# A change to a kernel

A Trainium2 kernel in Tile for eight cores. Each change is traced through the code before it is run; then its result is given, and at the end why.

## The inputs

From the reference program:

~~~python
D_MODEL = 2048
BATCH = 1
SEQ = 512
DEPTH = 1
HEAD_DIM = 128
GDN_HEADS = 8
GDN_WIDTH = GDN_HEADS * HEAD_DIM
GDN_CONV = 4
GDN_CHUNK = 64
MOBA_HEADS = 8
MOBA_WIDTH = MOBA_HEADS * HEAD_DIM
MOBA_BLOCK = 256
MOBA_TOPK = 3
MOBA_QCHUNK = 32
ROPE_THETA = 10000.0
EPS = 1e-6
N_BRANCH = 2
SPLIT_SIZES = [3 * GDN_WIDTH, GDN_WIDTH, GDN_HEADS, GDN_HEADS,
               3 * MOBA_WIDTH, MOBA_WIDTH, N_BRANCH * D_MODEL]
SPLIT_POINTS = [int(s) for s in np.cumsum(SPLIT_SIZES)[:-1]]
IN_COLS = int(sum(SPLIT_SIZES))
kernel_name = "hybrid_gdn_moba_gated_merge"
_drawn_inputs = setup_float32
def setup_float32(seed: int = 0) -> dict:
    key = jax.random.key(0)
    ks = jax.random.split(key, 14)
    f32 = jnp.float32
    x = jax.random.normal(ks[0], (BATCH, SEQ, D_MODEL), f32)
    norm_w = 1.0 + 0.02 * jax.random.normal(ks[1], (DEPTH, D_MODEL), f32)
    w_in = jax.random.normal(ks[2], (DEPTH, D_MODEL, IN_COLS), f32) * D_MODEL ** -0.5
    gdn_conv_w = jax.random.normal(ks[3], (DEPTH, GDN_CONV, 3 * GDN_WIDTH), f32) * GDN_CONV ** -0.5
    gdn_a_log = jnp.log(jax.random.uniform(ks[4], (DEPTH, GDN_HEADS), f32, 1.0, 16.0))
    dt = jnp.exp(jax.random.uniform(ks[5], (DEPTH, GDN_HEADS), f32, np.log(1e-3), np.log(1e-1)))
    gdn_dt_bias = dt + jnp.log(-jnp.expm1(-dt))
    gdn_norm_w = 1.0 + 0.02 * jax.random.normal(ks[6], (DEPTH, HEAD_DIM), f32)
    moba_q_norm_w = 1.0 + 0.02 * jax.random.normal(ks[7], (DEPTH, HEAD_DIM), f32)
    moba_k_norm_w = 1.0 + 0.02 * jax.random.normal(ks[8], (DEPTH, HEAD_DIM), f32)
    w_out_gdn = jax.random.normal(ks[9], (DEPTH, GDN_WIDTH, D_MODEL), f32) * GDN_WIDTH ** -0.5
    w_out_moba = jax.random.normal(ks[10], (DEPTH, MOBA_WIDTH, D_MODEL), f32) * MOBA_WIDTH ** -0.5
    w_o = jax.random.normal(ks[11], (DEPTH, D_MODEL, D_MODEL), f32) * D_MODEL ** -0.5
    return {"x": x, "norm_w": norm_w, "w_in": w_in, "gdn_conv_w": gdn_conv_w,
            "gdn_a_log": gdn_a_log, "gdn_dt_bias": gdn_dt_bias, "gdn_norm_w": gdn_norm_w,
            "moba_q_norm_w": moba_q_norm_w, "moba_k_norm_w": moba_k_norm_w,
            "w_out_gdn": w_out_gdn, "w_out_moba": w_out_moba, "w_o": w_o}
def setup_float32(seed=0):
    import zlib
    import numpy as np
    out = dict(_drawn_inputs(seed))
    spreads = {}
    factors = {'norm_w': 5.157, 'gdn_norm_w': 8.0, 'moba_q_norm_w': 8.0, 'moba_k_norm_w': 8.0}
    for name, (base, spread) in spreads.items():
        noise = np.random.default_rng([zlib.crc32(name.encode()), seed]).standard_normal(out[name].shape)
        drawn = base * np.exp(spread * noise) if base else spread * noise
        out[name] = __import__('jax').numpy.asarray(drawn.astype(out[name].dtype))
    for name, factor in factors.items():
        out[name] = (out[name] * factor).astype(out[name].dtype)
    return out
def setup_inputs():
    return {k: jnp.asarray(v).astype(jnp.bfloat16) for k, v in setup_float32(0).items()}
~~~

## The kernel

This version passes the check below. Lines that stand in the diff are not repeated here, as marked.

~~~python
import numpy as np
import ml_dtypes
import concourse.bass as bass
from concourse import mybir
BF = mybir.dt.bfloat16
F32 = mybir.dt.float32
F32R = mybir.dt.float32r
ACT = mybir.ActivationFunctionType
OP = mybir.AluOpType
EPS = 1e-6
T = 512
C_GQ, C_GK, C_GV, C_GZ, C_GB = 0, 1024, 2048, 3072, 4096
# ... lines 13 to 19 stand in the diff
    upper = i[:, None] <= i[None, :]
# ... lines 21 to 27 stand in the diff
        bj, bi = i[:, None] // s, i[None, :] // s
        lm[:, n, :] = np.where((bi == bj + 1) & (bi % 2 == 1), -1.0, 0.0)
    t["lmask"] = lm.astype(bf)
    t["eye"] = np.eye(128, dtype=np.float32).astype(bf)
    t["cmask"] = np.where(i[None, :] <= i[:, None], 0.0, -1e30).astype(bf)
    inv = 10000.0 ** (-np.arange(0, 128, 2, dtype=np.float64) / 128)
    ang = inv[:, None] * np.arange(T, dtype=np.float64)[None, :]
    c, s = np.cos(ang), np.sin(ang)
    t["cos"] = np.concatenate([c, c], 0).astype(np.float32)
    t["sin"] = np.concatenate([s, -s], 0).astype(np.float32)
    sel = np.zeros((8, 128, 2), np.float32)
    for r in range(8):
        for g in range(4):
            sel[r, 32 * g + r, 0] = 1.0
            sel[r, 32 * g + 8 + r, 1] = 1.0
    t["sel"] = sel
    return t
def kernel(tc, ins, outs):
    nc = tc.nc
    out = outs[0][0]
    x, w = ins["x"][0], ins["w_in"][0]
    pid = nc.sync.partition_id()
    tab = {k: nc.inline_tensor(v, name="tb_" + k) for k, v in _tables().items()}
    V, S, G, PE = nc.vector, nc.scalar, nc.gpsimd, nc.tensor
    with tc.tile_pool(name="sb", bufs=1) as sb, \
         tc.tile_pool(name="tmp", bufs=1) as tmp, \
         tc.tile_pool(name="tmp2", bufs=2) as tmp2, \
         tc.tile_pool(name="wp", bufs=6) as wp, \
         tc.tile_pool(name="pj", bufs=2, space=bass.MemoryType.PSUM) as pj, \
         tc.tile_pool(name="pg", bufs=4, space=bass.MemoryType.PSUM) as pg, \
         tc.tile_pool(name="pm", bufs=2, space=bass.MemoryType.PSUM) as pm:
        def st(name, shape, dt=BF):
            return sb.tile(shape, dt, name=name)
        ea = st("ea", [128, 8, T])
# ... lines 62 to 101 stand in the diff
            load_w(t[:, 8:16, :], (8, 16), col, 128)
# ... lines 103 to 116 stand in the diff
        nc.sync.dma_start(out=adt[:, 0:1], in_=ins["gdn_a_log"][0:1, bass.ds(pid, 1)].partition_broadcast(128))
# ... lines 118 to 124 stand in the diff
        wmk = wtile("wmk", C_MK)
        cos = st("cos", [128, T], F32)
        nc.sync.dma_start(out=cos[:], in_=tab["cos"][:, :])
        sin = st("sin", [128, T], F32)
        nc.sync.dma_start(out=sin[:], in_=tab["sin"][:, :])
        wmq = wtile("wmq", C_MQ)
        wmv = wtile("wmv", C_MV)
        cmask = st("cmask", [128, 128])
        nc.sync.dma_start(out=cmask[:], in_=tab["cmask"][:, :])
        wgz = wtile("wgz", C_GZ)
        wmz = wtile("wmz", C_MZ)
        wg2 = []
        for i in range(2):
            t = wt_(f"wg2{i}")[:].rearrange("p (k c) -> p k c", c=256)
            load_w(t, (8 * i, 8 * i + 8), C_GM, 256)
            wg2.append(t)
        def colslab(name, src):
            t = wt_(name)[:].rearrange("p (k c) -> p k c", c=256)
            nc.sync.dma_start(out=t, in_=src[:, bass.ds(pid * 256, 256)].rearrange("(k p) c -> p k c", p=128))
            return t
# ... lines 145 to 189 stand in the diff
            return r
        def colsum(sq, pool, tag, weight):
            ps = pool.tile([128, 4], F32, name="cs_ps", tag=tag)
            for a in range(4):
                PE.matmul(ps[:, a:a + 1], sq[:, a * 128:(a + 1) * 128], weight[:], start=True, stop=True)
            return ps
        def rowcast(col, pool, tag):
            ps = pool.tile([128, T], F32, name="rc_ps", tag=tag)
# ... lines 198 to 229 stand in the diff
                V.scalar_tensor_tensor(acc[:], pre[:, 1 + j:1 + j + T], cwT[:, 4 * s + j:4 * s + j + 1], acc[:], op0=OP.mult, op1=OP.add)
            th = tmp.tile([128, T], F32, name="cth")
            S.activation(th[:], acc[:], ACT.Tanh)
            o = st(name + "s", [128, T])
            V.scalar_tensor_tensor(o[:], th[:], 1.0, acc[:], op0=OP.add, op1=OP.mult)
            return o
        def sumsq(sv):
            sq = tmp2.tile([128, T], BF, name="sq")
# ... lines 238 to 263 stand in the diff
        PE.matmul(cc_ps[:, 0:4], cumu[:], g[:], start=True, stop=True)
        PE.matmul(cc_ps[:, 4:8], chunk1[:], g[:], start=True, stop=True)
        ncum = st("ncum", [128, 4], F32)
        V.tensor_scalar(ncum[:], cc_ps[:, 0:4], -1.0, None, op0=OP.mult)
        ecum = st("ecum", [128, 4], F32)
        S.activation(ecum[:], cc_ps[:, 0:4], ACT.Exp)
        ekd = st("ekd", [128, 4], F32)
        V.tensor_tensor(ekd[:], cc_ps[:, 4:8], ncum[:], op=OP.add)
        S.activation(ekd[:], ekd[:], ACT.Exp)
        cr_ps = pg.tile([128, 4, 128], F32, name="cr_ps", tag="pg")
        for p in range(4):
            PE.matmul(cr_ps[:, p, :], g[:, p:p + 1].to_broadcast([128, 128]), cumu[:], start=True, stop=True)
        ecrow = st("ecrow", [128, T], F32)
        S.activation(ecrow[:], cr_ps[:].rearrange("p a t -> p (a t)"), ACT.Exp)
        cm = st("cm", [128, 4, 128], F32)
        V.tensor_tensor(cm[:], cr_ps[:], dmask[:].unsqueeze(1).to_broadcast([128, 4, 128]), op=OP.add)
# ... lines 280 to 293 stand in the diff
        qeps = st("qeps", [128, 4], F32)
        V.tensor_scalar(qeps[:], qs_ps[:], EPS, 128.0 * EPS, op0=OP.add, op1=OP.mult)
        beta = st("beta", [128, 4], F32)
        V.tensor_scalar(beta[:], bcol[:], 0.5, 0.5, op0=OP.mult, op1=OP.add)
        brk = st("brk", [128, 4], F32)
        V.tensor_tensor(brk[:], beta[:], rk[:], op=OP.mult)
        nbrk = st("nbrk", [128, 4], F32)
        V.tensor_scalar(nbrk[:], brk[:], -1.0, None, op0=OP.mult)
        brk2 = st("brk2", [128, 4], F32)
        V.tensor_tensor(brk2[:], brk[:], rk[:], op=OP.mult)
        V.tensor_tensor(ekd[:], ekd[:], rk[:], op=OP.mult)
        kk_ps = pg.tile([128, 4, 128], F32, name="kk_ps", tag="pg")
        qk_ps = pg.tile([128, 4, 128], F32, name="qk_ps", tag="pg")
        for p in range(4):
            sl = slice(p * 128, (p + 1) * 128)
            PE.matmul(kk_ps[:, p, :], kT[:, sl], kT[:, sl], start=True, stop=True)
        AT = st("AT", [128, 4, 128])
        for p in range(4):
            V.scalar_tensor_tensor(AT[:, p, :], kk_ps[:, p, :], brk2[:, p:p + 1], DT[:, p, :], op0=OP.mult, op1=OP.mult)
        for p in range(4):
            sl = slice(p * 128, (p + 1) * 128)
            PE.matmul(qk_ps[:, p, :], kT[:, sl], qT[:, sl], start=True, stop=True)
        QDT = st("QDT", [128, 4, 128])
        for p in range(4):
            V.scalar_tensor_tensor(QDT[:, p, :], qk_ps[:, p, :], rk[:, p:p + 1], DT[:, p, :], op0=OP.mult, op1=OP.mult)
        qdec = st("qdec", [128, T])
        G.tensor_tensor(qdec[:], qT[:], ecrow[:], op=OP.mult)
        CT = []
        for n in range(len(LEVELS)):
            c = st(f"CT{n}", [128, 4, 128])
            (V if n < 2 else G).tensor_tensor(c[:], AT[:], lmask[:, n, :].unsqueeze(1).to_broadcast([128, 4, 128]), op=OP.mult)
            CT.append(c)
        eye2 = eye[:].unsqueeze(1).to_broadcast([128, 2, 128])
        XTs, Xs = [], []
        for hp in range(2):
            bsl = slice(2 * hp, 2 * hp + 2)
            XT = tmp2.tile([128, 2, 128], BF, name=f"XT{hp}")
            V.tensor_tensor(XT[:], CT[0][:, bsl, :], eye2, op=OP.add)
            X_ps = pg.tile([128, 2, 128], BF, name="X_ps0", tag="pg")
            for q in range(2):
                PE.transpose(X_ps[:, q, :], XT[:, q, :], eye[:])
            X = tmp2.tile([128, 2, 128], BF, name=f"X{hp}")
            S.copy(X[:], X_ps[:])
            XTs.append(XT)
            Xs.append(X)
        for n in range(1, len(LEVELS)):
            last = n == len(LEVELS) - 1
            for hp in range(2):
                X, XT = Xs[hp], XTs[hp]
                W_ps = pg.tile([128, 2, 128], F32, name="W_ps", tag="pg")
                for q in range(2):
                    PE.matmul(W_ps[:, q, :], CT[n][:, 2 * hp + q, :], X[:, q, :], start=True, stop=True)
                Vt = tmp2.tile([128, 2, 128], BF, name=f"Vt{hp}")
                V.tensor_tensor(Vt[:], W_ps[:], eye2, op=OP.add)
                XX = pg.tile([128, 2, 2, 128], F32, name="XX_ps", tag="pg")
                for q in range(2):
                    PE.matmul(XX[:, 0, q, :], Vt[:, q, :], XT[:, q, :], start=True, stop=True)
                if not last:
                    for q in range(2):
                        PE.matmul(XX[:, 1, q, :], XT[:, q, :], Vt[:, q, :], start=True, stop=True)
                    X = tmp2.tile([128, 2, 128], BF, name=f"X{hp}")
                    S.copy(X[:], XX[:, 1])
                    Xs[hp] = X
                XT = tmp2.tile([128, 2, 128], BF, name=f"XT{hp}")
                V.tensor_copy(XT[:], XX[:, 0])
                XTs[hp] = XT
        ps = project(wgv, "psgv")
        vT = conv_silu(ps, 2, "gv")
        rhs = st("rhs", [128, 4, 256])
        kd = st("kd", [128, 4, 128])
        kt_ps = pg.tile([128, 4, 128], BF, name="kt_ps", tag="pg")
        for p in range(4):
            PE.transpose(kt_ps[:, p, :], kT[:, p * 128:(p + 1) * 128], eye[:])
        V.tensor_tensor(rhs[:, :, 128:256], kt_ps[:], ecum[:].unsqueeze(2).to_broadcast([128, 4, 128]), op=OP.mult)
        V.tensor_tensor(kd[:], kt_ps[:], ekd[:].unsqueeze(2).to_broadcast([128, 4, 128]), op=OP.mult)
        vt_ps = pg.tile([128, 4, 128], BF, name="vtk_ps", tag="pg")
        for p in range(4):
            PE.transpose(vt_ps[:, p, :], vT[:, p * 128:(p + 1) * 128], eye[:])
        V.tensor_tensor(rhs[:, :, 0:128], vt_ps[:], rkinv[:].unsqueeze(2).to_broadcast([128, 4, 128]), op=OP.mult)
        u = st("u", [128, 4, 128])
        wn = st("wn", [128, 4, 128])
        for hp in range(2):
            uw_ps = pg.tile([128, 2, 256], F32, name="uw_ps", tag="pg")
            for q in range(2):
                PE.matmul(uw_ps[:, q, :], XTs[hp][:, q, :], rhs[:, 2 * hp + q, :], start=True, stop=True)
            bsl = slice(2 * hp, 2 * hp + 2)
            V.tensor_tensor(wn[:, bsl, :], uw_ps[:, :, 128:256], nbrk[:, bsl].unsqueeze(2).to_broadcast([128, 2, 128]), op=OP.mult)
            V.tensor_tensor(u[:, bsl, :], uw_ps[:, :, 0:128], brk[:, bsl].unsqueeze(2).to_broadcast([128, 2, 128]), op=OP.mult)
        MT = st("MT", [128, 4, 128])
        M_ps = pg.tile([128, 4, 128], F32, name="M_ps", tag="pg")
        for p in range(1, 3):
            PE.matmul(M_ps[:, p, :], wn[:, p, :], kd[:, p, :], start=True, stop=True)
        S.copy(MT[:, 1:3, :], M_ps[:, 1:3, :])
        Z_ps = pg.tile([128, 4, 128], F32, name="Z_ps", tag="pg")
        for p in range(4):
            PE.matmul(Z_ps[:, p, :], wn[:, p, :], QDT[:, p, :], start=True, stop=True)
        ZT = st("ZT", [128, T])
        V.tensor_tensor(ZT[:], Z_ps[:].rearrange("p a t -> p (a t)"), qdec[:], op=OP.add)
        Ss = [None]
        for c in range(3):
            S_ps = pg.tile([128, 128], F32, name="S_ps", tag="pg")
            PE.matmul(S_ps[:], kd[:, c, :], u[:, c, :], start=True, stop=(c == 0))
            if c:
                PE.matmul(S_ps[:], MT[:, c, :], Ss[c][:], start=False, stop=True)
            Sn = st(f"S{c + 1}", [128, 128])
            if c:
                V.scalar_tensor_tensor(Sn[:], Ss[c][:], ecrow[:, c * 128 + 127:c * 128 + 128], S_ps[:], op0=OP.mult, op1=OP.add)
            else:
                V.tensor_copy(Sn[:], S_ps[:])
            Ss.append(Sn)
        o_ps = pg.tile([128, T], F32, name="o_ps", tag="pg")
        for c in range(4):
            csl = slice(c * 128, c * 128 + 128)
            PE.matmul(o_ps[:, csl], u[:, c, :], QDT[:, c, :], start=True, stop=(c == 0))
            if c:
                PE.matmul(o_ps[:, csl], Ss[c][:], ZT[:, csl], start=False, stop=True)
        osq = tmp2.tile([128, T], BF, name="sq")
        S.activation(osq[:], o_ps[:], ACT.Square)
        om_ps = colsum(osq, pg, "pg", onesm)
        fo = st("fo", [128, 4], F32)
        V.tensor_tensor(fo[:], om_ps[:], qeps[:], op=OP.add)
        fo = rsqrt_col(fo, "fo2", F32R)
# ... lines 416 to 430 stand in the diff
            S.activation(sq[:], ps[:], ACT.Square)
            xw = tmp.tile([128, T], F32, name="xw")
# ... lines 433 to 439 stand in the diff
            V.tensor_tensor(t2[64:128, :], xw[0:64, :], sin[0:64, :], op=OP.mult)
            t1 = tmp.tile([128, T], F32, name="t1")
            V.tensor_tensor(t1[:], xw[:], cos[:], op=OP.mult)
            o = st(name, [128, T], F32R)
            if norm_rows:
                V.tensor_tensor(t1[:], t1[:], t2[:], op=OP.add)
                f_ps = rowcast(f, pm, "pm")
                V.tensor_tensor(o[:], t1[:], f_ps[:], op=OP.mult)
            else:
                V.tensor_tensor(o[:], t1[:], t2[:], op=OP.add)
            return o, f
        scale = 128.0 ** -0.5
        mk, _ = qk_rope(wmk, 2, "mk", True)
        mq, fq = qk_rope(wmq, 1, "mq", False)
# ... lines 454 to 463 stand in the diff
            n = 128 * (i + 1)
            s_ps = pm.tile([128, T], F32, name="s_ps", tag="pm")
            PE.matmul(s_ps[:, 0:n], mq[:, i * 128:(i + 1) * 128], mk[:, 0:n], start=True, stop=False)
            PE.matmul(s_ps[:, i * 128:n], eye[:], cmask[:], start=False, stop=True)
            mx = tmp2.tile([128, 1], F32, name="mx")
            V.reduce_max(mx[:], s_ps[:, 0:n], axis=mybir.AxisListType.X)
            nmx = tmp2.tile([128, 1], F32, name="nmx")
            V.scalar_tensor_tensor(nmx[:], mx[:], -1.0, fq[:, i:i + 1], op0=OP.mult, op1=OP.mult)
            pe_ = tmp2.tile([128, T], F32, name="pexp")
            rsum = tmp2.tile([128, 1], F32, name="rsum")
            S.activation(pe_[:, 0:n], s_ps[:, 0:n], ACT.Exp, bias=nmx[:, 0:1], scale=fq[:, i:i + 1], accum_out=rsum[:, 0:1])
            rinv = tmp2.tile([128, 1], F32, name="rinv")
            V.reciprocal(rinv[:], rsum[:])
            pn = tmp2.tile([128, T], BF, name="pn")
            V.tensor_scalar(pn[:, 0:n], pe_[:, 0:n], rinv[:, 0:1], None, op0=OP.mult)
            pt_ps = pm.tile([128, T], BF, name="pt_ps", tag="pm")
            for j in range(i + 1):
                PE.transpose(pt_ps[:, j * 128:(j + 1) * 128], pn[:, j * 128:(j + 1) * 128], eye[:])
            PT = st(f"PT{i}", [128, T])
            S.copy(PT[:, 0:n], pt_ps[:, 0:n])
# ... lines 484 to 490 stand in the diff
        V.scalar_tensor_tensor(og[:], o_ps[:], nvT[:, 0:1], szg[:], op0=OP.mult, op1=OP.mult)
# ... lines 492 to 505 stand in the diff
            ps = pj.tile([128, 2, 256], F32, name="yps", tag="pj")
            for n, (e, wt) in enumerate(((ea, wog), (eb, wom))):
                for r in range(8):
                    PE.matmul(ps[:, n, :], wt[:, r, ct * 128:(ct + 1) * 128], e[:, r, hs], start=(r == 0), stop=(r == 7))
            t = [tmp2.tile([128, 256], F32, name=f"yt{n}") for n in range(2)]
# ... lines 511 to 521 stand in the diff
            gates2(1)
            for h in range(2):
                for ct in range(2):
                    ystage(h, ct)
                    gather(2 + 2 * h + ct, em[h][ct][:], mg[h][ct][:], "R p f -> S p R f")
            for a in range(4):
                ps = pj.tile([128, 256], F32, name="ops", tag="pj")
                tsl = slice((a % 2) * 128, (a % 2) * 128 + 128)
                for n in range(16):
                    j, r = n // 8, n % 8
                    k = 2 * r + j
# ... lines 533 to 537 stand in the diff
~~~

## The check

Each version is built for the chip and then run in the instruction-level simulator with its race detector on. The run must end, and the outputs must be finite and agree with the reference within bounds. A version can fail by a data race, a semaphore race, a deadlock, NaN or inf, wrong values, a read of memory that it has not written, or a refusal by the build. The simulator fills memory that was never written with NaN and refuses most reads of bytes that still belong to an earlier tile. Tile gives a tile its slot at its first write; tiles of one tag take their slots in the order in which the code first writes them, while other ready work may be reordered; a deadlock over slots is found when the kernel is built.

## Change 1, to the kernel above

~~~diff
--- before.py
+++ after.py
@@ -13,7 +13,7 @@
 C_MQ, C_MK, C_MV, C_MZ, C_GG, C_GM = 4112, 5136, 6160, 7184, 8208, 10256
 LEVELS = (1, 2, 4, 8, 16, 32, 64)
 def input_shard_spec():
-    return {}
+    return {"x": (None, ("core_a", "core_b", "hbm"), None)}
 def _tables():
     bf = ml_dtypes.bfloat16
     i = np.arange(128)
@@ -21,7 +21,6 @@
     t = {}
     t["cumu"] = upper.astype(np.float32)
     t["chunk1"] = np.ones((128, 128), np.float32)
-    t["eyef"] = np.eye(128, dtype=np.float32)
     t["dmask"] = np.where(upper, 0.0, -1e30).astype(np.float32)
     lm = np.zeros((128, len(LEVELS), 128), np.float32)
     for n, s in enumerate(LEVELS):
@@ -62,40 +61,23 @@
         eb = st("eb", [128, 8, T])
         em = [[st(f"em{h}{j}", [128, 8, 256]) for j in range(2)] for h in range(2)]
         groups = [list(range(8))]
-        xt = st("xt", [128, 4, 2048])
-        eo = [xt[:, a, :].rearrange("p (r f) -> p r f", r=8) for a in range(4)]
-        hT = st("hT", [128, 16, T])
+        x2 = st("x2", [128, 1024])
+        hTs = [st(f"hT{j}", [128, 8, 256]) for j in range(4)]
         eye = st("eye", [128, 128])
         vecs = st("vecs", [32, 128])
+        for h, q in enumerate((nc.sync, nc.scalar)):
+            q.dma_start(out=x2[h * 64:h * 64 + 64, :], in_=x[:, h * 1024:(h + 1) * 1024])
+        nc.sync.dma_start(out=eye[:], in_=tab["eye"][:, :])
+        nc.scalar.dma_start(out=vecs[0:16, :], in_=ins["norm_w"][0].rearrange("(k p) -> k p", p=128))
+        KS = [(8 * h + 2 * j + c, j, 2 * c + h) for j in range(4) for c in range(2) for h in range(2)]
+        def hk(j, kk, a=None):
+            v = hTs[j][:].rearrange("p r (k t) -> p r k t", k=4)[:, :, kk, :]
+            return v if a is None else v[:, 2 * a:2 * a + 2, :]
         def wt_(name):
             return wp.tile([128, 2048], BF, name=name, tag="w")
-        wg1 = [wt_(f"wg1{i}")[:].rearrange("p (k c) -> p k c", c=256) for i in range(2)]
-        def load_x(c):
-            nc.sync.dma_start(out=xt[:, :, c * 256:(c + 1) * 256],
-                              in_=x[:, c * 256:(c + 1) * 256].rearrange("(a p) d -> p a d", p=128))
         def load_w(t, ks, col, n):
             nc.sync.dma_start(out=t,
                               in_=w[ks[0] * 128:ks[1] * 128, bass.ds(pid * n + col, n)].rearrange("(k p) c -> p k c", p=128))
-        nc.scalar.dma_start(out=eye[:], in_=tab["eye"][:, :])
-        nc.scalar.dma_start(out=vecs[0:16, :], in_=ins["norm_w"][0].rearrange("(k p) -> k p", p=128))
-        load_x(0)
-        load_w(wg1[0][:, 0:4, :], (0, 4), C_GG, 256)
-        load_x(1)
-        load_x(2)
-        load_w(wg1[0][:, 4:8, :], (4, 8), C_GG, 256)
-        load_x(3)
-        nc.scalar.dma_start(out=vecs[28:29, :], in_=ins["gdn_norm_w"][:, :])
-        nc.scalar.dma_start(out=vecs[29:30, :], in_=ins["moba_q_norm_w"][:, :])
-        nc.scalar.dma_start(out=vecs[30:31, :], in_=ins["moba_k_norm_w"][:, :])
-        cwr = ins["gdn_conv_w"][0].rearrange("j (s c) -> j s c", s=3)
-        for s in range(3):
-            nc.sync.dma_start(out=vecs[16 + 4 * s:20 + 4 * s, :], in_=cwr[:, s, bass.ds(pid * 128, 128)])
-        load_x(4)
-        load_w(wg1[1][:, 0:4, :], (8, 12), C_GG, 256)
-        load_x(5)
-        load_x(6)
-        load_w(wg1[1][:, 4:8, :], (12, 16), C_GG, 256)
-        load_x(7)
         def wtile(name, col):
             t = wt_(name)[:].rearrange("p (k c) -> p k c", c=128)
             load_w(t[:, 0:8, :], (0, 8), col, 128)
@@ -103,14 +85,76 @@
             return t
         wab = st("wab", [128, 16, 32])
         G.memset(wab[:], 0.0)
+        wgk = wtile("wgk", C_GK)
+        wg1 = [wt_(f"wg1{i}")[:].rearrange("p (k c) -> p k c", c=256) for i in range(2)]
+        load_w(wg1[0][:, 0:4, :], (0, 4), C_GG, 256)
+        load_w(wg1[0][:, 4:8, :], (4, 8), C_GG, 256)
+        warm = st("warm", [128, T])
+        V.memset(warm[:], 0.0)
+        wact = st("wact", [128, 1], F32)
+        S.activation(wact[:], warm[:, 0:1], ACT.Tanh)
+        mhalf = st("mhalf", [128, 4], F32)
+        G.memset(mhalf[:], -0.5)
+        ones = st("ones", [128, 1])
+        G.memset(ones[:], 1.0)
+        onesm = st("onesm", [128, 1])
+        G.memset(onesm[:], 1.0 / 128.0)
+        wps = pj.tile([128, T], F32, name="wps", tag="pj")
+        for i in range(14):
+            PE.matmul(wps[:], warm[:, 0:128], warm[:], start=True, stop=True)
+        eyer = st("eyer", [128, 128], F32R)
+        V.tensor_copy(eyer[:], eye[:])
+        eyep = st("eyep", [128, 64], F32)
+        V.tensor_tensor(eyep[:], eye[:, 0:64], eye[:, 64:128], op=OP.add)
+        ss = st("ss", [128, 2], F32)
+        junk = st("junk", [128, 2, 512])
+        S.activation(junk[:, 0, :], x2[:, 0:512], ACT.Square, accum_out=ss[:, 0:1])
+        V.scalar_tensor_tensor(junk[:, 1, :], x2[:, 512:1024], 1.0, x2[:, 512:1024], op0=OP.mult, op1=OP.mult, accum_out=ss[:, 1:2])
+        vt_ps = pg.tile([128, 32], BF, name="vt_ps", tag="pg")
+        PE.transpose(vt_ps[:, 0:16], vecs[0:16, :], eye[0:16, 0:16])
+        nwT = st("nwT", [128, 16], F32)
+        V.tensor_copy(nwT[:], vt_ps[:, 0:16])
+        ss_ps = pg.tile([64, 1], F32, name="ss_ps", tag="pg")
+        for i in range(2):
+            PE.matmul(ss_ps[:], eyep[:], ss[:, i:i + 1], start=(i == 0), stop=(i == 1))
+        vx = st("vx", [64, 1], F32)
+        V.tensor_scalar(vx[:], ss_ps[:], 1.0 / 2048.0, EPS, op0=OP.mult, op1=OP.add)
+        rr = st("rr", [64, 1], F32R)
+        G.tensor_tensor(rr[:], vx[:], mhalf[0:64, 0:1], op=OP.pow)
+        tp = pg.tile([128, 8, 128], BF, name="tp", tag="pg")
+        for c in range(8):
+            PE.transpose(tp[:, c, :], x2[:, c * 128:(c + 1) * 128], eye[:])
+        xTn = st("xTn", [128, 8, 2, 64], F32)
+        nwb = nwT[:].rearrange("p (h c) -> p c h", h=2).unsqueeze(3).to_broadcast([128, 8, 2, 64])
+        for i in range(2):
+            V.tensor_tensor(xTn[:, 4 * i:4 * i + 4], tp[:, 4 * i:4 * i + 4, :].rearrange("p c (h t) -> p c h t", h=2),
+                            nwb[:, 4 * i:4 * i + 4], op=OP.mult)
+        rb_ps = pg.tile([128, 64], F32, name="rb_ps", tag="pg")
+        PE.matmul(rb_ps[:], rr[:, 0:1].to_broadcast([64, 128]), eyer[0:64, 0:64], start=True, stop=True)
+        hTm = [st(f"hTm{j}", [128, 4, 64]) for j in range(4)]
+        with tc.collective(replica_groups=groups, sems=4, shared_outs=[t[:] for t in hTs]) as cc:
+            for j in range(4):
+                V.tensor_tensor(hTm[j][:], xTn[:, 2 * j:2 * j + 2].rearrange("p c h t -> p (c h) t"),
+                                rb_ps[:].unsqueeze(1).to_broadcast([128, 4, 64]), op=OP.mult)
+                inc = cc.remote_dma_broadcast_einops(hTs[j][:], hTm[j][:].rearrange("p k t -> p (k t)"),
+                                                     remote_sem=cc.sems[j], repeat="R p f -> S p R f")
+                cc.wait_inc(cc.sems[j], inc, acquire=[hTs[j][:]])
+        G.tensor_copy(wab[0:1, 0, 0:1], hTm[1][0:1, 0, 0:1])
+        G.tensor_copy(wg1[1][0:1, 0, 0:1], hTm[1][0:1, 0, 0:1])
         nc.sync.dma_start(out=wab[:, :, 0:16], in_=w[:, C_GB:C_GB + 16].rearrange("(k p) c -> p k c", p=128))
-        wgk = wtile("wgk", C_GK)
+        load_w(wg1[1][:, 0:4, :], (8, 12), C_GG, 256)
+        load_w(wg1[1][:, 4:8, :], (12, 16), C_GG, 256)
+        wgq = wtile("wgq", C_GQ)
+        nc.scalar.dma_start(out=vecs[28:29, :], in_=ins["gdn_norm_w"][:, :])
+        nc.scalar.dma_start(out=vecs[29:30, :], in_=ins["moba_q_norm_w"][:, :])
+        nc.scalar.dma_start(out=vecs[30:31, :], in_=ins["moba_k_norm_w"][:, :])
+        cwr = ins["gdn_conv_w"][0].rearrange("j (s c) -> j s c", s=3)
+        for s in range(3):
+            nc.sync.dma_start(out=vecs[16 + 4 * s:20 + 4 * s, :], in_=cwr[:, s, bass.ds(pid * 128, 128)])
         cumu = st("cumu", [128, 128], F32)
         nc.sync.dma_start(out=cumu[:], in_=tab["cumu"][:, :])
         chunk1 = st("chunk1", [128, 128], F32)
         nc.sync.dma_start(out=chunk1[:], in_=tab["chunk1"][:, :])
-        eyef = st("eyef", [128, 128], F32)
-        nc.sync.dma_start(out=eyef[:], in_=tab["eyef"][:, :])
         sel = st("sel", [128, 2], F32)
         nc.sync.dma_start(out=sel[:], in_=tab["sel"][bass.ds(pid, 1), :, :].rearrange("o p c -> (o p) c"))
         adt = st("adt", [128, 2])
@@ -118,7 +162,6 @@
         nc.sync.dma_start(out=adt[:, 1:2], in_=ins["gdn_dt_bias"][0:1, bass.ds(pid, 1)].partition_broadcast(128))
         dmask = st("dmask", [128, 128], F32)
         nc.sync.dma_start(out=dmask[:], in_=tab["dmask"][:, :])
-        wgq = wtile("wgq", C_GQ)
         lmask = st("lmask", [128, len(LEVELS), 128])
         nc.sync.dma_start(out=lmask[:], in_=tab["lmask"][:, :, :])
         wgv = wtile("wgv", C_GV)
@@ -145,45 +188,10 @@
         wog = colslab("wog", ins["w_out_gdn"][0])
         wom = colslab("wom", ins["w_out_moba"][0])
         wo = [colslab(f"wo{i}", ins["w_o"][0, i * 1024:(i + 1) * 1024, :]) for i in range(2)]
+        x64 = wp.tile([64, 8, 256], BF, name="x64", tag="w")
+        nc.sync.dma_start(out=x64[:], in_=x.rearrange("t (s f) -> t s f", s=8))
+        xr = wp.tile([64, 8, 256], BF, name="xr", tag="w")
         xres = st("xres", [128, 4, 256])
-        nc.sync.dma_start(out=xres[:], in_=x[:, bass.ds(pid * 256, 256)].rearrange("(k p) c -> p k c", p=128))
-        ones = st("ones", [128, 1])
-        G.memset(ones[:], 1.0)
-        onesm = st("onesm", [128, 1])
-        G.memset(onesm[:], 1.0 / 128.0)
-        warm = st("warm", [128, T])
-        V.memset(warm[:], 0.0)
-        wact = st("wact", [128, 1], F32)
-        S.activation(wact[:], warm[:, 0:1], ACT.Tanh)
-        wps = pj.tile([128, T], F32, name="wps", tag="pj")
-        for i in range(8):
-            PE.matmul(wps[:], warm[:, 0:128], warm[:], start=True, stop=True)
-        vt_ps = pg.tile([128, 32], BF, name="vt_ps", tag="pg")
-        PE.transpose(vt_ps[:, 0:16], vecs[0:16, :], eye[0:16, 0:16])
-        nwT = st("nwT", [128, 16], F32)
-        V.tensor_copy(nwT[:], vt_ps[:, 0:16])
-        ps_g1 = [pm.tile([128, T], F32, name=f"psg1{ct}", tag="pm") for ct in range(2)]
-        for k in range(16):
-            tp = pg.tile([128, T], BF, name="tp", tag="pg")
-            for a in range(4):
-                PE.transpose(tp[:, a * 128:(a + 1) * 128], xt[:, a, k * 128:(k + 1) * 128], eye[:])
-            if k % 2:
-                S.activation(hT[:, k, :], tp[:], ACT.Copy, scale=nwT[:, k:k + 1])
-            else:
-                V.tensor_scalar(hT[:, k, :], tp[:], nwT[:, k:k + 1], None, op0=OP.mult)
-            for ct in range(2):
-                PE.matmul(ps_g1[ct][:], wg1[k // 8][:, k % 8, ct * 128:(ct + 1) * 128], hT[:, k, :], start=(k == 0), stop=(k == 15))
-        ssq = st("ssq", [128, 4], F32)
-        for a in range(4):
-            junk = em[a // 2][a % 2][:].rearrange("p r f -> p (r f)")
-            if a % 2:
-                S.activation(junk, xt[:, a, :], ACT.Square, accum_out=ssq[:, a:a + 1])
-            else:
-                V.scalar_tensor_tensor(junk, xt[:, a, :], 1.0, xt[:, a, :], op0=OP.mult, op1=OP.mult, accum_out=ssq[:, a:a + 1])
-        eyer = st("eyer", [128, 128], F32R)
-        V.tensor_copy(eyer[:], eyef[:])
-        mhalf = st("mhalf", [128, 4], F32)
-        G.memset(mhalf[:], -0.5)
         def rsqrt_col(arg, name, dt=F32):
             r = st(name, [128, 4], dt)
             G.tensor_tensor(r[:], arg[:], mhalf[:], op=OP.pow)
@@ -198,32 +206,22 @@
             for a in range(4):
                 PE.matmul(ps[:, a * 128:(a + 1) * 128], col[:, a:a + 1].to_broadcast([128, 128]), eyer[:], start=True, stop=True)
             return ps
-        vx = st("vx", [128, 4], F32)
-        V.tensor_scalar(vx[:], ssq[:], 1.0 / 2048.0, EPS, op0=OP.mult, op1=OP.add)
-        rcol = rsqrt_col(vx, "rcol", F32R)
-        rb_ps = rowcast(rcol, pg, "pg")
-        rb = st("rb", [128, T], F32)
-        S.copy(rb[:], rb_ps[:])
-        th1 = st("th1", [128, 2, 2, 256])
-        for ct in range(2):
-            u = tmp2.tile([128, T], F32, name="gu", tag="gu")
-            V.scalar_tensor_tensor(u[:], ps_g1[ct][:], 0.5, rb[:], op0=OP.mult, op1=OP.mult)
-            S.activation(th1[:, :, ct, :], u[:].rearrange("p (h t) -> p h t", h=2), ACT.Tanh)
         vt2_ps = pg.tile([128, 32], BF, name="vt2_ps", tag="pg")
         PE.transpose(vt2_ps[:, 0:31], vecs[0:31, :], eye[0:31, 0:31])
         cwT = st("cwT", [128, 12], F32)
         V.tensor_scalar(cwT[:], vt2_ps[:, 16:28], 0.5, None, op0=OP.mult)
         nvT = st("nvT", [128, 3], F32)
         V.tensor_copy(nvT[:], vt2_ps[:, 28:31])
+        V.tensor_scalar(nvT[:, 0:1], nvT[:, 0:1], 0.5, None, op0=OP.mult)
         def project(wt, name):
             ps = pj.tile([128, T], F32, name=name, tag="pj")
             for k in range(16):
-                PE.matmul(ps[:], wt[:, k, :], hT[:, k, :], start=(k == 0), stop=(k == 15))
+                PE.matmul(ps[:], wt[:, KS[k][0], :], hk(*KS[k][1:]), start=(k == 0), stop=(k == 15))
             return ps
         def conv_silu(ps, s, name):
             pre = tmp2.tile([128, T + 4], BF, name="pre")
             G.memset(pre[:, 0:4], 0.0)
-            V.tensor_tensor(pre[:, 4:], ps[:], rb[:], op=OP.mult)
+            S.copy(pre[:, 4:], ps[:])
             acc = tmp2.tile([128, T], F32, name="cacc")
             V.tensor_scalar(acc[:], pre[:, 4:], cwT[:, 4 * s + 3:4 * s + 4], None, op0=OP.mult)
             for j in (2, 1, 0):
@@ -238,26 +236,28 @@
             S.activation(sq[:], sv[:], ACT.Square)
             return colsum(sq, pg, "pg", ones)
         abp = pg.tile([128, T], F32, name="abp", tag="pg")
-        for k in range(16):
-            j = k % 4
-            PE.matmul(abp[32 * j:32 * j + 32, :], wab[:, k, :], hT[:, k, :], start=(k < 4), stop=(k >= 12))
+        psgk = pj.tile([128, T], F32, name="psgk", tag="pj")
+        ps_g1 = [pm.tile([128, T], F32, name=f"psg1{ct}", tag="pm") for ct in range(2)]
+        th1 = st("th1", [128, 2, 2, 256])
+        for n, (k, j, kk) in enumerate(KS):
+            PE.matmul(psgk[:], wgk[:, k, :], hk(j, kk), start=(n == 0), stop=(n == 15))
+        for n, (k, j, kk) in enumerate(KS):
+            g4 = n % 4
+            PE.matmul(abp[32 * g4:32 * g4 + 32, :], wab[:, k, :], hk(j, kk), start=(n < 4), stop=(n >= 12))
         absb = st("absb", [128, T], F32)
         S.copy(absb[:], abp[:])
         abc = pg.tile([128, 4, 2], F32, name="abc", tag="pg")
         for a in range(4):
             PE.matmul(abc[:, a, :], absb[:, a * 128:(a + 1) * 128], sel[:], start=True, stop=True)
         bcol = st("bcol", [128, 4], F32)
-        V.tensor_tensor(bcol[:], abc[:, :, 0], rcol[:], op=OP.mult)
-        gcol = st("gcol", [128, 4], F32)
-        V.tensor_tensor(gcol[:], abc[:, :, 1], rcol[:], op=OP.mult)
-        S.activation(bcol[:], bcol[:], ACT.Tanh, scale=0.5)
+        S.activation(bcol[:], abc[:, :, 0], ACT.Tanh, scale=0.5)
         adtf = st("adtf", [128, 2], F32)
         V.tensor_copy(adtf[:], adt[:])
         ea_ = st("expa", [128, 1], F32)
         S.activation(ea_[:], adtf[:, 0:1], ACT.Exp)
         V.tensor_scalar(ea_[:], ea_[:], -1.0, None, op0=OP.mult)
         sp = st("sp", [128, 4], F32)
-        S.activation(sp[:], gcol[:], ACT.Softplus, bias=adtf[:, 1:2])
+        S.activation(sp[:], abc[:, :, 1], ACT.Softplus, bias=adtf[:, 1:2])
         g = st("g", [128, 4], F32)
         V.tensor_scalar(g[:], sp[:], ea_[:, 0:1], None, op0=OP.mult)
         cc_ps = pg.tile([128, 8], F32, name="cc_ps", tag="pg")
@@ -280,14 +280,17 @@
         DT = st("DT", [128, 4, 128], F32)
         for p in range(4):
             S.activation(DT[:, p, :], cm[:, p, :], ACT.Exp, bias=ncum[:, p:p + 1])
-        ps = project(wgk, "psgk")
-        kT = conv_silu(ps, 1, "gk")
+        kT = conv_silu(psgk, 1, "gk")
         ks_ps = sumsq(kT)
         kss = st("kss", [128, 4], F32)
         V.tensor_scalar(kss[:], ks_ps[:], EPS, None, op0=OP.add)
         rk = rsqrt_col(kss, "rk")
         rkinv = st("rkinv", [128, 4], F32)
         V.tensor_tensor(rkinv[:], kss[:], rk[:], op=OP.mult)
+        for ct in range(2):
+            for n, (k, j, kk) in enumerate(KS):
+                PE.matmul(ps_g1[ct][:], wg1[k // 8][:, k % 8, ct * 128:(ct + 1) * 128], hk(j, kk), start=(n == 0), stop=(n == 15))
+            S.activation(th1[:, :, ct, :], ps_g1[ct][:].rearrange("p (h t) -> p h t", h=2), ACT.Tanh, scale=0.5)
         ps = project(wgq, "psgq")
         qT = conv_silu(ps, 0, "gq")
         qs_ps = sumsq(qT)
@@ -416,15 +419,11 @@
         fo_ps = rowcast(fo, pg, "pg")
         def silu_z(wt, name):
             ps = project(wt, name + "ps")
-            uu = tmp2.tile([128, T], F32, name="gu", tag="gu")
-            V.scalar_tensor_tensor(uu[:], ps[:], 0.5, rb[:], op0=OP.mult, op1=OP.mult)
             th = tmp.tile([128, T], F32, name="zth")
-            S.activation(th[:], uu[:], ACT.Tanh)
+            S.activation(th[:], ps[:], ACT.Tanh, scale=0.5)
             sz = st(name, [128, T])
-            V.scalar_tensor_tensor(sz[:], th[:], 1.0, uu[:], op0=OP.add, op1=OP.mult)
+            V.scalar_tensor_tensor(sz[:], th[:], 1.0, ps[:], op0=OP.add, op1=OP.mult)
             return sz
-        vxe = st("vxe", [128, 4], F32)
-        V.tensor_scalar(vxe[:], vx[:], EPS, None, op0=OP.mult)
         def qk_rope(wt, nv, name, norm_rows):
             ps = project(wt, name + "ps")
             sq = tmp.tile([128, T], BF, name="sqm")
@@ -433,7 +432,7 @@
             S.activation(xw[:], ps[:], ACT.Copy, scale=nvT[:, nv:nv + 1])
             ms = colsum(sq, pm, "pm", onesm)
             f = st(name + "f", [128, 4], F32)
-            V.tensor_tensor(f[:], ms[:], vxe[:], op=OP.add)
+            V.tensor_scalar(f[:], ms[:], EPS, None, op0=OP.add)
             f = rsqrt_col(f, name + "f2", F32R if norm_rows else F32)
             t2 = tmp.tile([128, T], F32, name="t2")
             V.tensor_tensor(t2[0:64, :], xw[64:128, :], sin[64:128, :], op=OP.mult)
@@ -454,10 +453,10 @@
         V.tensor_scalar(fq[:], fq[:], scale, None, op0=OP.mult)
         vps = pj.tile([128, 4, 128], F32, name="vps", tag="pj")
         for a in range(4):
-            for k in range(16):
-                PE.matmul(vps[:, a, :], hT[:, k, a * 128:(a + 1) * 128], wmv[:, k, :], start=(k == 0), stop=(k == 15))
+            for n, (k, j, kk) in enumerate(KS):
+                PE.matmul(vps[:, a, :], hk(j, kk, a), wmv[:, k, :], start=(n == 0), stop=(n == 15))
         mv = st("mv", [128, 4, 128])
-        V.tensor_tensor(mv[:], vps[:], rcol[:].unsqueeze(2).to_broadcast([128, 4, 128]), op=OP.mult)
+        S.copy(mv[:], vps[:])
         szm = silu_z(wmz, "szm")
         ob = st("ob", [128, T])
         for i in range(4):
@@ -484,7 +483,7 @@
             ot_ps = pm.tile([128, 128], F32, name="ot_ps", tag="pm")
             for j in range(i + 1):
                 PE.matmul(ot_ps[:], mv[:, j, :], PT[:, j * 128:(j + 1) * 128], start=(j == 0), stop=(j == i))
-            V.tensor_tensor(ob[:, i * 128:(i + 1) * 128], ot_ps[:], szm[:, i * 128:(i + 1) * 128], op=OP.mult)
+            V.scalar_tensor_tensor(ob[:, i * 128:(i + 1) * 128], ot_ps[:], 0.5, szm[:, i * 128:(i + 1) * 128], op0=OP.mult, op1=OP.mult)
         szg = silu_z(wgz, "szg")
         oa = st("oa", [128, T])
         og = tmp.tile([128, T], F32, name="og")
@@ -492,14 +491,12 @@
         V.tensor_tensor(oa[:], og[:], fo_ps[:], op=OP.mult)
         th2 = [st(f"th2{h}", [128, 2, 256]) for h in range(2)]
         def gates2(h):
-            hs = slice(h * 256, h * 256 + 256)
             ps = pj.tile([128, 2, 256], F32, name="g2ps", tag="pj")
             for ct in range(2):
-                for k in range(16):
-                    PE.matmul(ps[:, ct, :], wg2[k // 8][:, k % 8, ct * 128:(ct + 1) * 128], hT[:, k, hs], start=(k == 0), stop=(k == 15))
-            uu = tmp.tile([128, 2, 256], F32, name="gu2")
-            V.scalar_tensor_tensor(uu[:], ps[:], 0.5, rb[:, hs].unsqueeze(1).to_broadcast([128, 2, 256]), op0=OP.mult, op1=OP.mult)
-            S.activation(th2[h][:], uu[:], ACT.Tanh)
+                for n, (k, j, kk) in enumerate(KS):
+                    PE.matmul(ps[:, ct, :], wg2[k // 8][:, k % 8, ct * 128:(ct + 1) * 128], hk(j, kk)[:, 4 * h:4 * h + 4, :],
+                              start=(n == 0), stop=(n == 15))
+            S.activation(th2[h][:], ps[:], ACT.Tanh, scale=0.5)
         mg = [[st(f"mg{h}{j}", [128, 256]) for j in range(2)] for h in range(2)]
         def ystage(h, ct):
             hs = slice(h * 256, h * 256 + 256)
@@ -511,11 +508,16 @@
             V.scalar_tensor_tensor(t[0][:], th1[:, h, ct, :], 1.0, ps[:, 0, :], op0=OP.add, op1=OP.mult)
             V.scalar_tensor_tensor(t[1][:], th2[h][:, ct, :], 1.0, ps[:, 1, :], op0=OP.add, op1=OP.mult)
             V.tensor_tensor(mg[h][ct][:], t[0][:], t[1][:], op=OP.add)
-        with tc.collective(replica_groups=groups, sems=10,
-                           shared_outs=[ea[:], eb[:], xt[:]] + [e[:] for p in em for e in p]) as cc:
+        with tc.collective(replica_groups=groups, sems=11,
+                           shared_outs=[ea[:], eb[:], xr[:]] + [t[:] for t in hTs] + [e[:] for p in em for e in p]) as cc:
             def gather(sem, dst, src, pat):
                 inc = cc.remote_dma_broadcast_einops(dst, src, remote_sem=cc.sems[sem], repeat=pat)
                 cc.wait_inc(cc.sems[sem], inc, acquire=[dst])
+            inc = cc.remote_dma_broadcast_einops(xr[:], x64[:], remote_sem=cc.sems[10], rearrange="R p S f -> S p R f")
+            cc.wait_inc(cc.sems[10], inc, acquire=[xr[:]])
+            xr2 = xr[:].rearrange("p (a b) f -> p b a f", b=2)
+            for b in range(2):
+                nc.sync.dma_start(out=xres[64 * b:64 * b + 64, :, :], in_=xr2[:, b])
             gather(0, ea[:], oa[:], "R p f -> S p R f")
             gather(1, eb[:], ob[:], "R p f -> S p R f")
             gates2(0)
@@ -533,5 +535,5 @@
                     PE.matmul(ps[:], em[a // 2][j][:, r, tsl], wo[k // 8][:, k % 8, :], start=(n == 0), stop=(n == 15))
                 osb = st(f"osb{a}", [128, 256])
                 V.scalar_tensor_tensor(osb[:], ps[:], 0.5, xres[:, a, :], op0=OP.mult, op1=OP.add)
-                gather(6 + a, eo[a], osb[:], "R p f -> S p R f")
-                nc.sync.dma_start(out=out[a * 128:(a + 1) * 128, :], in_=xt[:, a, :])
+                gather(6 + a, hTs[a][:], osb[:], "R p f -> S p R f")
+                nc.sync.dma_start(out=out[a * 128:(a + 1) * 128, :], in_=hTs[a][:].rearrange("p r f -> p (r f)"))
~~~

### Trace

1. The diff, in order.
 - `input_shard_spec`: `x` is split on its token axis over eight cores; `x = ins["x"][0]` becomes [64, 2048].
 - `eyef` leaves; `xt`, `hT` become `x2` [128,1024] and four `hTs[j]` [128,8,256].
 - `KS`, `hk` index them.
 - The norm moves in front: `ss`, `ss_ps`, `rr`, `tp`, `xTn`, `rb_ps`, `hTm` (tag `pg`), then a collective with 4 semaphores.
 - Loads are reordered behind two one-element `G.tensor_copy` lines.
 - `x64` and `xr` join tag `w`; `xres` now comes from `xr`.
 - `rb`, `rcol`, `vxe`, `gu` leave; consumers lose their row scale.
 - Factors of 0.5 move to `nvT` and `ob`.
 - The last collective has 11 semaphores; `xr` and `hTs` are shared, and `hTs[a]` receives the output.

2. Does `x2` match `KS`? Partition 64h+t holds token t, columns 1024h to 1024h+1023. Transpose c puts feature 1024h+128c+p at `tp[p, c, 64h+t]`, which is chunk k = 8h+c. `nwb` reads `nwT[:, 8h+c]`. `hTm[j]` flattens (c h) over `xTn[:, 2j:2j+2]`, so kk = 2c'+h with k = 8h+2j+c'. `KS` has `(8*h+2*j+c, j, 2*c+h)`. First entry (0,0,0); second (8,0,1); the ninth, j=2,c=0,h=0, is (4,2,0); last (15,3,3). All sixteen k occur once. Agreement holds.

3. The norm. `eyep` has ones at (t,t) and (64+t,t), so `ss_ps[t]` sums both halves and both columns of `ss`: 4 × 512 = 2048 terms, with start at i=0 and stop at i=1. `rr` is F32R from GpSimd out of SBUF `vx`, so no PSUM reaches GpSimd. `rb_ps[:, t]` is rr[t] on all partitions. `hTm` takes one PSUM input and one SBUF input, as the Trainium skill permits for a VectorE instruction. `tp` is 8×128×2 = 2048 bytes, one bank; each transpose writes 128 two-byte elements with unit step, whole aligned words.

4. Who writes before the first reads? `eye`, `vecs[0:16]` and `x2` are DMA-written; `mhalf`, `ones`, `onesm` and `eyer` now precede their users. `vecs[0:31]` is filled by rows 0-15, 16-27, 28, 29, 30 before `vt2_ps`. `wab` is memset, touched, then its first 16 columns are loaded. `wg1[1]` is touched in one element and then both halves loaded. `psgk` and `ps_g1` are written before use. No missing writer is printed.

5. Does removing the row scale leave a factor behind? `hTs` is fully normalised, so `bcol`, `sp`, `mv`, `pre` drop it. RoPE uses `ms + EPS` in place of `ms + EPS*vx`, the same ratio. `silu_z` now gives (tanh(z/2)+1)·z, twice silu: `ob` multiplies by 0.5, and `nvT[:,0:1]` is halved for `og`. `nvT` columns 1 and 2 stay whole. Gate tanh uses scale 0.5. The values balance.

6. Token order: `hk` yields [128, 8, 64], token 64r+t. With `a` it takes ranks 2a and 2a+1, 128 tokens; `gates2(h)` takes ranks 4h to 4h+3, 256 tokens. `xr` on rank S holds [p, R, f]; with R=2a+b, `xres[64b+p, a]` is token 128a+64b+p, as the output needs. It relies on shard order following rank order; the spec names three axes and no printed line contradicts that order.

7. Matmul operands: out `ps[:]` is [128,512] and the moving operand is [8,64], 512 columns; stationary `hk(j,kk,a)` is [2,64], 128 columns. The counts agree and every step stays within a partition. `rr` broadcast and `eyer[0:64,0:64]` are both F32R with K=64.

8. PSUM slots: the order on `pg` is `vt_ps`, `ss_ps`, `tp`, `rb_ps`, `vt2_ps`, `abp`, each releasable without a later one. `ps_g1` holds both `pm` slots until `th1`; the next `pm` user is RoPE, later. `pj`: `wps`, `psgk`, then the projections. Nothing circular appears there. SBUF shrinks: 32 KiB of `xt` and `hT` leave for 16 KiB of `hTs` and roughly 10 KiB of small tiles, and `rb`, `gu`, `gu2` leave too.

9. Tag `w`, six slots: `wgk, wg10, wg11, wgq, wgv, wmk, wmq, wmv, wgz, wmz, wg20, wg21, wog, wom, wo0, wo1, x64, xr`. Can `x64` get a slot? When it asks, `wg20, wg21, wog, wom, wo0, wo1` fill all six. Only `gates2` can free the first two; the others need gathered data. `gates2` stands after the `xr` transfer in code, but it is PE work needing `wg2`, `hTs` and a `pj` slot after `szg`; none of those data comes from `x64` or `xr`. It may therefore run first: the last reads, n=14 for `wg20` and n=15 for `wg21`, free two slots, one for `x64`, one for `xr`. That closes unless entry to the collective ties `hTs` reads to a ready signal that also needs `xr`'s slot. The printed lines alone do not decide that.

10. Can a peer overwrite `hTs[0]` while `gates2(1)` still reads it? A peer's `gather(6, ...)` sends `osb[0]`, which reads `xres`, hence `xr` from every core. This core sends `x64` into `xr` only once `xr` has its slot, and step 9 shows that needs both `wg20` and `wg21` released, so all `gates2` matmuls are complete. The overwrite is ordered by that chain, and the `xr` semaphore is index 10 of 11, separate from 0-9.

11. Weighing: indices, scales, writers and operands close. The riskiest new access is the remote output write into `hTs[a]`, closed by the `xr` chain through `xres[:, a, :]`. What remains is the slot dependence of step 9, where a cycle would appear at build only if reads of `hTs` inside the collective follow a joint ready signal. Printed lines do not show such an edge, so the forecast is that the version passes, with a build-time deadlock as the main alternative.

Verdict before the run: it passes the check (chance of passing: 60 in 100).

### Result

The version was refused by the build.

~~~text
AssertionError: matmul: the stationary operand (lhsT) lowers to [[2048, 128], [256, 2], [1, 64]], which must be a [K, M] pattern with exactly one free dimension (got 3 dims including the partition dim); slice or rearrange lhsT so its free dims merge (the compiler back end: "RHS AP can only have one free dimension")
~~~

## Trying a fix

The message refuses a stationary operand of [[2048, 128], [256, 2], [1, 64]]. A row of `hTs[j]` holds 8*256 = 2048 elements. `hk(j, kk, a)` takes ranks 2a and 2a+1, 256 elements apart, with 64 contiguous tokens each. These two free dimensions cannot merge, because the other three `kk` blocks lie between the ranks. Only the `vps` matmul passes this view as lhsT; the other `hk` calls stream it as rhs. The change set this off when it replaced the contiguous `hT[:, k, a * 128:(a + 1) * 128]`; step 7 counted 128 columns but not dimensions. A repair can take one rank per stationary operand. Two matmuls, writing PSUM partitions 0-63 and 64-127, give that while keeping the gather layout and needing no copy.

~~~diff
--- before.py
+++ after.py
@@ -73,5 +73,5 @@
         def hk(j, kk, a=None):
             v = hTs[j][:].rearrange("p r (k t) -> p r k t", k=4)[:, :, kk, :]
-            return v if a is None else v[:, 2 * a:2 * a + 2, :]
+            return v if a is None else v[:, a, :]
         def wt_(name):
             return wp.tile([128, 2048], BF, name=name, tag="w")
@@ -454,6 +454,7 @@
         vps = pj.tile([128, 4, 128], F32, name="vps", tag="pj")
         for a in range(4):
-            for n, (k, j, kk) in enumerate(KS):
-                PE.matmul(vps[:, a, :], hk(j, kk, a), wmv[:, k, :], start=(n == 0), stop=(n == 15))
+            for b in range(2):
+                for n, (k, j, kk) in enumerate(KS):
+                    PE.matmul(vps[64 * b:64 * b + 64, a, :], hk(j, kk, 2 * a + b), wmv[:, k, :], start=(n == 0), stop=(n == 15))
         mv = st("mv", [128, 4, 128])
         S.copy(mv[:], vps[:])
~~~

Each lhsT becomes [128, 64] with one unit-step dimension, and rank 2a+b lands on rows 64b to 64b+63, the old token order. The halves use different PSUM quadrants and every group ends before the next starts, so the start flags erase no open sum. New is the 64-column tile at partition 64; `abp` already uses partial column tiles. The larger risk was hidden: slots for `x64` and `xr`, or `hTs` reads beside the ready signals. Chance of passing: 64 in 100.

The patched version deadlocked.

~~~text
concourse.bass_interp.DeadlockException: Deadlock detected!
Tile x64_283 (needed by I-284, InstDMACopy from kernel.py::192) is waiting for a slot of tag 'w' of pool 'wp' (bufs=6); all of that tag's slots are held by wg20_271, wg21_273, wo0_279, wo1_281, wog_275, wom_277.
If the tiles on a line above must be live at the same time, raise bufs= for their tag or give some of them another tag.
Core 0, ins I-1156, InstRemoteDMABroadcastHostgenTriggerAnt from kernel.py::512 deadlocked waiting for instruction I-284, InstDMACopy from kernel.py::192 to start in instruction I-1156
Core 0, ins I-1158, InstRemoteDMABroadcastHostgenTriggerAnt from kernel.py::517 deadlocked waiting for instruction I-284, InstDMACopy from kernel.py::192 to complete in instruction I-1158
[cut]
~~~

### A second try, on top of the first

The first fault is gone: the build passed `vps`, and a deadlock that it hid now shows. `x64` waits for a slot of tag `w`, held by `wg20`, `wg21`, `wog`, `wom`, `wo0` and `wo1`. Only `gates2` can free the first two; the others need gathered data. I-1156 at the collective's opening waits for the `x64` load to start, as `xr` takes its slot after `x64`. The change put `hTs` into `shared_outs`, yet `gates2` reads `hTs` inside the block, so those reads likely follow the opening, which closes the cycle; the cut message does not show that edge. A repair must finish these reads before the opening. Moving both calls ahead of the block does so and keeps the six slots. Separate slots would leave `hTs` read after it is offered to peers.

~~~diff
--- before.py
+++ after.py
@@ -510,4 +510,6 @@
             V.scalar_tensor_tensor(t[1][:], th2[h][:, ct, :], 1.0, ps[:, 1, :], op0=OP.add, op1=OP.mult)
             V.tensor_tensor(mg[h][ct][:], t[0][:], t[1][:], op=OP.add)
+        gates2(0)
+        gates2(1)
         with tc.collective(replica_groups=groups, sems=11,
                            shared_outs=[ea[:], eb[:], xr[:]] + [t[:] for t in hTs] + [e[:] for p in em for e in p]) as cc:
@@ -522,6 +524,4 @@
             gather(0, ea[:], oa[:], "R p f -> S p R f")
             gather(1, eb[:], ob[:], "R p f -> S p R f")
-            gates2(0)
-            gates2(1)
             for h in range(2):
                 for ct in range(2):
~~~

`gates2` needs only `wg2`, `hTs` and two `pj` slots, all obtainable before the collective. Its last reads free two `w` slots, one for `x64` and one for `xr`, so the opening can proceed, and every read of `hTs` precedes the peers' output writes. No tile or byte is added and the `pj` order stays. Left untested are the `xr` exchange, its rank order against the shards, and the final values, none of which has run to the end yet. Chance of passing: 77 in 100.

The patched version passed the check.

The check confirms that one rank per stationary operand builds, and that moving `gates2` ends the deadlock; the patched version was not run on a chip. Both patches cure. The second gives up overlap of `gates2` with the gathers. That the `hTs` reads wait for the opening is inferred: the printed part of the message does not show that edge, and the passing run only agrees with it. "A repair must finish these reads before the opening" is too strong for the deadlock alone: separate slots for `x64` and `xr` would also end the wait for tag `w`. It would take away the chain of step 10, so the reads in `gates2(1)` would rest on another order against the peers' output writes. "every read of `hTs`" holds for `gates2`; the output DMAs read it later.

## Why change 1 failed

The builder's message gives the deciding rule: a matmul's stationary operand is [K, M] with one free dimension, and moving operands are not named there. Before the change, `hT[:, k, a * 128:(a + 1) * 128]` was a single run.

The second fault has its own rule. A collective's opening that offers a buffer needs that buffer's slot. Work that must free the slot may therefore not depend on the opening. Before the change neither `x64` nor `xr` asked for a slot of tag `w`, and `gates2` read `hT`, which was not in `shared_outs`.

On a chip. The build refuses this version, so no program exists and nothing reaches a chip.

The trace in hindsight. Step 7 was at the first fault and closed it wrongly: "stationary `hk(j,kk,a)` is [2,64], 128 columns. The counts agree and every step stays within a partition." It counted elements and let stationary and moving operands share a pattern. Step 11 repeated "operands close".

Step 9 named the second fault's condition, a cycle "unless entry to the collective ties `hTs` reads to a ready signal that also needs `xr`'s slot", but settled on "It may therefore run first". The first try's run showed the deadlock on `x64`, with `wg20` and `wg21` still held. Step 11's main alternative was thus real, though the build's refusal hid it.

Step 10 rested on a chain that could not start, since `x64` never got its slot. In the patched version the `gates2` reads stand before the opening, so the order no longer needs the slots.

The deciding steps 2, 3 and 5 hold on recount, and step 6's index arithmetic does too; its shard order was left as an assumption, and the passing run agrees with it. In step 1, "(tag `pg`)" fits only `ss_ps`, `tp` and `rb_ps`; `hTm` and the others in that list are SBUF tiles made by `st`.

To carry over. When a change re-lays a tile that some matmul takes as its first (stationary) operand, write out that operand's [step, count] pairs and check that the free dimensions merge into one; a matching column count is not enough. When a tile offered to peers shares a tag, check also that nothing which must free its slot, or the slot of a tile ahead of it in the tag, waits for the collective's opening, as a read of another offered tile inside the block can.
